# A change to a kernel

A Trainium2 kernel in raw Bass. Each change is traced through the code before it is run; then its result is given, and at the end why.

## The inputs

From the reference program:

~~~python
D_MODEL = 2048
BATCH = 1
SEQ = 256
DEPTH = 1
DEC_BATCH = 8
DEC_SEQ = 8
PAST_LEN = 2048
PAGE_SIZE = 128
MIX_WIDTH = D_MODEL
POOL_WIDTH = MIX_WIDTH // 2
POOL_WINDOWS = (2, 4, 8, 16)
POOL_GROUP = POOL_WIDTH // len(POOL_WINDOWS)
POOL_BUF = max(POOL_WINDOWS) - 1
RWKV_WIDTH = MIX_WIDTH - POOL_WIDTH
HEAD_DIM = 64
N_HEADS = RWKV_WIDTH // HEAD_DIM
DECAY_LORA = 64
AAA_LORA = 64
GATE_LORA = 160
SHIFT_WIDTH = 3 * RWKV_WIDTH + DECAY_LORA + AAA_LORA + GATE_LORA
PROJ_WIDTH = POOL_WIDTH + SHIFT_WIDTH
LNX_EPS = 64e-5
RMS_EPS = 1e-6
N_EXPERTS = 16
N_EXPERT_GROUPS = 4
EXPERTS_PER_GROUP = N_EXPERTS // N_EXPERT_GROUPS
TOP_K = 2
GROUP_SCORE_K = 2
D_EXPERT = D_MODEL // 2
MOE_BLOCK = 128
kernel_name = "hybrid_pool_rwkv7_moe_adaln_step"
~~~

The reference program's inputs, by name, type and shape:

~~~text
x_prompt: float32 [1, 256, 2048]
x_sample: float32 [8, 8, 2048]
state_wkv: float32 [1, 8, 16, 64, 64]
state_pool: float32 [1, 8, 15, 1024]
state_shift: float32 [1, 8, 3360]
c_prompt: float32 [1, 2048]
c_sample: float32 [8, 2048]
w_ada: float32 [1, 2048, 12288]
b_ada: float32 [1, 12288]
norm1_g: float32 [1, 2048]
norm2_g: float32 [1, 2048]
w_in: float32 [1, 2048, 4384]
w_pool: float32 [1, 4, 256, 256]
pool_scale: float32 [1, 1024]
mu_shift: float32 [1, 3360]
w0: float32 [1, 1024]
w2: float32 [1, 64, 1024]
a0: float32 [1, 1024]
a2: float32 [1, 64, 1024]
g2: float32 [1, 160, 1024]
k_k: float32 [1, 1024]
k_a: float32 [1, 1024]
r_k: float32 [1, 1024]
lnx_w: float32 [1, 1024]
lnx_b: float32 [1, 1024]
w_out: float32 [1, 2048, 2048]
w_router: float32 [2048, 16]
b_router: float32 [16]
w_gate: float32 [1, 16, 2048, 1024]
w_up: float32 [1, 16, 2048, 1024]
w_down: float32 [1, 16, 1024, 2048]
final_g: float32 [2048]
~~~

## The kernel

This version passes the check below. Parts that the changes do not touch are left out, as marked.

~~~python
from contextlib import ExitStack
import concourse.bass as bass
from concourse import mybir
from concourse.alu_op_type import AluOpType as ALU
ACT = mybir.ActivationFunctionType
AX = mybir.AxisListType
F32 = mybir.dt.float32
I32 = mybir.dt.int32
U32 = mybir.dt.uint32
P = 128
D = 2048
KT = D // P
NP_TOK, NB, NL = 256, 8, 8
T = NP_TOK + NB * NL
TILES = [(0, 128), (128, 128), (256, 64)]
# ... lines 16 to 24 left out
C = 64
# ... lines 26 to 43 left out
def at(first, n=1):
    return slice(first, first + n) if isinstance(first, int) else bass.ds(first, n)
def earlier(eng, sem, turns, each=1):
    if not isinstance(turns, int) or turns > 0:
        eng.wait_ge(sem, turns * each)
# ... lines 49 to 70 left out
def build(nc, A, O):
    ctx = ExitStack()
    with ctx:
# ... lines 74 to 80 left out
        PS = ctx.enter_context(nc.psum_tensor("PS", [P, 8, 512], F32))
        ident = sb("ident", [P, P])
        eps = sb("eps", [P, 2])
        PT = sb("PT", [P, P])
# ... lines 85 to 113 left out
        past_pe, past_ve, past_pool = (sem(n) for n in "past_pe past_ve past_pool".split())
# ... lines 115 to 122 left out
def phase_a(nc, A, O, sb, sem, sc, G):
    PS, ident, eps, PT, bT, adaT, silT = (G[k] for k in "PS ident eps PT bT adaT silT".split())
    hT, wbuf, abuf, sprevT, spT, onesb, onesd, asum = (G[k] for k in "hT wbuf abuf sprevT spT onesb onesd asum".split())
    w_in, w_ada4, ld_w, ld_wide, wide, wo = (G[k] for k in "w_in w_ada4 ld_w ld_wide wide wo".split())
    part = [v.rearrange("p k n -> p (k n)")[:, 0:UNIT].rearrange("p (k n) -> p k n", k=4)
            for v in (abuf[:, 0], abuf[:, 1], G["catT"])]
    with ExitStack() as es:
        x = sb("x_a", [P, 3, D], scope=sc)
        junk = sb("junk", [P, D], scope=sc)
        crow = sb("crow", [NC9, D], scope=sc)
# ... lines 133 to 141 left out
        ld_c, ld_s, ld_p, ld_b, ld_pool = (sem(n, sc) for n in "ld_c ld_s ld_p ld_b ld_pool".split())
        ld_a = [sem(f"ld_a{j}", sc) for j in range(3)]
        hlo_ok, w1_done = (sem(n, sc) for n in "hlo_ok w1_done".split())
        id_ready, prow_zero, cs_ready = (sem(n, sc) for n in "id_ready prow_zero cs_ready".split())
        t_par, t_c, t_s, t_pool, t_x, x_evac, ada_mm, ada_used = (
            sem(n, sc) for n in "t_par t_c t_s t_pool t_x x_evac ada_mm ada_used".split())
        ada_copied, ada_red, par_ev, c_ev, sq_done, sqrt_done, xs_done, gp_seq, ve_seq, sil_a, x_evac2 = (
            sem(n, sc) for n in "ada_copied ada_red par_ev c_ev sq_done sqrt_done xs_done gp_seq ve_seq sil_a x_evac2".split())
        block = es.enter_context(nc.Block())
        @block.sync
        def _(sp):
# ... lines 153 to 162 left out
            rows = [("mu_shift", 0, 0, 24)] + [(n, 24 + 8 * k, 0, 8) for k, n in enumerate(
# ... lines 164 to 180 left out
        def _(act):
            for i, (t0, n) in enumerate(TILES):
# ... lines 183 to 190 left out
            for i, (t0, n) in enumerate(TILES):
# ... lines 192 to 196 left out
            for i, (t0, n) in enumerate(TILES):
                nc.scalar.activation(ss2[0:n, i:i + 1], ss[0:n, i:i + 1], ACT.Sqrt, bias=eps[0:n, 0:1],
                                     scale=1.0 / D).then_inc(sqrt_done, 1)
            for k in range(0, KT, 2):
                act.wait_ge(t_x, k + 1)
                nc.scalar.copy(hT[:, k, :], PS[:, 4 + k % 4, 0:T]).then_inc(x_evac, 1)
        @block.gpsimd
        def _(pool):
            nc.gpsimd.memset(eps[:, 0:1], RMS_EPS)
            nc.gpsimd.memset(eps[:, 1:2], LNX_EPS).then_inc(gp_seq, 1)
            nc.gpsimd.memset(ident[:, :], 0.0).then_inc(gp_seq, 1)
            pool.wait_ge(gp_seq, 2)
            nc.gpsimd.affine_select(out=ident[:, :], in_=ident[:, :], compare_op=ALU.not_equal, fill=1.0, base=0,
# ... lines 210 to 217 left out
        def _(pe):
            pe.wait_ge(id_ready, 1)
            pe.wait_ge(cs_ready, 1)
            for k in range(KT):
                m = nc.tensor.transpose(PS[:, 0, k * NC9:(k + 1) * NC9], crow[:, k * P:(k + 1) * P],
                                        ident[0:NC9, 0:NC9])
# ... lines 224 to 236 left out
            def turn(i):
                pe.wait_ge(ada_copied, i + 1)
                ada_turn(nc, PS[:, 3, :], asum, ident).then_inc(ada_mm, 1)
# ... lines 240 to 255 left out
            nc.tensor.transpose(PS[:, 1, 0:NROW], prow[0:NROW, :], ident[0:NROW, 0:NROW])
            pe.wait_ge(ld_b, 16)
            nc.tensor.transpose(PS[:, 1, P:P + NADA], brow[:, :], ident[0:NADA, 0:NADA]).then_inc(t_par, 1)
            pe.wait_ge(ld_s, 16)
            for j in range(27):
                n = min(P, SH - j * P)
                m = nc.tensor.transpose(PS[0:n, 2, j * NB:(j + 1) * NB], srow[:, j * P:j * P + n],
                                        ident[0:NB, 0:NB])
            m.then_inc(t_s, 1)
            pe.wait_ge(ld_pool, 16)
            for j in range(8):
                m = nc.tensor.transpose(PS[:, 4 + j // 4, (j % 4) * 120:(j % 4) * 120 + 120],
                                        poolrow[:, j * P:(j + 1) * P], ident[0:120, 0:120])
# ... lines 269 to 275 left out
            for k in range(KT):
                if k >= 4:
                    pe.wait_ge((x_evac, x_evac2)[k % 2], k // 2 - 1)
                for i, (t0, n) in enumerate(TILES):
                    m = nc.tensor.transpose(PS[:, 4 + k % 4, t0:t0 + n], x[0:n, i, k * P:(k + 1) * P],
                                            ident[0:n, 0:n])
# ... lines 282 to 292 left out
        def _(ve):
# ... lines 294 to 305 left out
            def ada_store(i):
# ... lines 307 to 312 left out
                rows = slice(GROUPS[i], GROUPS[i] + 8)
# ... lines 314 to 336 left out
            for i, (t0, n) in enumerate(TILES):
# ... lines 338 to 340 left out
            for i, (t0, n) in enumerate(TILES):
# ... lines 342 to 345 left out
            scales(slice(0, 8))
# ... lines 347 to 353 left out
            modulate(nc, ve, o, hT, gs, adaT[:, SH_A:SH_A + KT, :], done=hlo_ok, ks=(0, 4))
            ada_copy(2)
            ada_store(2)
            scales(slice(8, 16))
# ... lines 358 to 365 left out
def ada_turn(nc, psum, asum, ident):
    for m_ in range(4):
        m = nc.tensor.transpose(psum[:, m_ * P:(m_ + 1) * P], asum[:, m_ * P:(m_ + 1) * P], ident[:, :])
# ... lines 369 to 373 left out
def modulate(nc, ve, o, hT, gs, sh, here=None, done=None, ks=range(0, KT, 4)):
    for k0 in ks:
# ... lines 376 to 394 left out
def phase_b(nc, A, O, sb, sem, sc, G):
    PS, ident, eps, PT, bT, adaT, silT, catT = (G[k] for k in "PS ident eps PT bT adaT silT catT".split())
    hT, wbuf, abuf, sprevT, spT, onesb, onesd, asum = (
        G[k] for k in "hT wbuf abuf sprevT spT onesb onesd asum".split())
    w_in, w_ada, ld_w, ld_wide, wide, wo = (G[k] for k in "w_in w_ada ld_w ld_wide wide wo".split())
# ... lines 400 to 402 left out
    with ExitStack() as es:
        t = lambda name, shape, dt=F32: sb(name, shape, dt, scope=sc)
        s = lambda names: [sem(n, None if n in ("ld_lora", "ld_sraw", "out_w", "out_p") else sc)
                           for n in names.split()]
        EW = EXT + NB * EXTS
        sraw, s0t, sfin, sout = (t(n, [P, NB, C]) for n in "sraw s0t sfin sout".split())
# ... lines 409 to 414 left out
        kk, rn, ka, k2, rk, bv, tb, yw = (t(n, [P, T]) for n in "kk rn ka k2 rk bv tb yw".split())
# ... lines 416 to 428 left out
        sg, aa, gg, cs, cse = (t(n, [P, T]) for n in "sg aa gg cs cse".split())
        cx = ka
        mrow, mcol, mx = (v[:, 0:P].bitcast(I32) for v in (cs, gg, sg))
        lam, ilam, lame = (t(n, [P, T]) for n in "lam ilam lame".split())
# ... lines 433 to 439 left out
        abd, invt, zbd = (t(n, [P, NCH, 2, C]) for n in "abd invt zbd".split())
        inv = t("inv", [P, NCH, C])
        mask_a, gs_, sgy, a4 = (G[n] for n in "mask_a gs_ sgy a4".split())
# ... lines 443 to 450 left out
        (t_s0, s0_ev, l_q, l_a, l_g, lev, z_ev, z_done, pc_ok, t_ss, sq_ok, ss_ev, t_bs, rk_ok, bs_ev, bk_ok,
# ... lines 452 to 454 left out
         sh_ev, out_p, mix_ev, ptok_ev, ext_ok, ext_used, lzs_ok, lora_ok) = s(
            "t_s0 s0_ev l_q l_a l_g lev z_ev z_done pc_ok t_ss sq_ok ss_ev t_bs rk_ok bs_ev bk_ok "
# ... lines 457 to 468 left out
        half = [slice(C * h, C * h + C) for h in range(2)]
        cut = lambda x_: x_.rearrange("p (c t) -> p c t", t=C)
        def mix_out(act, g):
            act.wait_ge(t_pool, g + 1)
            for m_ in range(2):
                m = nc.scalar.activation(catT[:, 2 * g + m_, :], W[2 + m_][:, 0:T], ACT.Copy,
                                         scale=PT[:, R_PS + 2 * g + m_:R_PS + 2 * g + m_ + 1])
            m.then_inc(mix_ev, 1)
        def masks(ve, o):
            ve.wait_ge(k_iota, 6)
            tt, ts = nc.vector.tensor_tensor, nc.vector.tensor_scalar
# ... lines 480 to 483 left out
            o.did(ts(mf[:, :], mx[:, :], float(NL), None, ALU.is_lt))
# ... lines 485 to 488 left out
            for n in range(6):
                o.settle()
                o.did(ts(mf[:, 0:C], mx[:, 0:C], float(2 ** n), None, ALU.is_ge))
                o.did(ts(mg[:, 0:C], mx[:, 0:C], float(2 ** (n + 1)), None, ALU.is_lt))
# ... lines 493 to 498 left out
                o.did(ts(mg[:, 0:C], mask_p[:, 0:C], -1.0, 1.0, ALU.mult, ALU.add))
# ... lines 500 to 502 left out
            o.did(ts(bmask[:, :], bmask_i[:, :], 0.0, None, ALU.is_ge))
            o.did(ts(mg[:, 0:NB], bmask_i[:, :], float(NL), None, ALU.is_lt))
# ... lines 505 to 541 left out
        def _(pool):
            for x_ in (ext, rmask):
                nc.gpsimd.memset(x_ if x_ is ext else x_[:], 1.0 if x_ is rmask else 0.0).then_inc(p_own, 1)
            for g, w in enumerate(WIN):
# ... lines 546 to 564 left out
            for r in half:
                nc.gpsimd.tensor_copy(ident2[r, :], ident[r, r]).then_inc(p_own, 1)
                pool.wait_ge(p_own, 15 + (r is half[1]))
# ... lines 568 to 580 left out
            def pair(i, last):
# ... lines 582 to 586 left out
                for h, r in enumerate(half):
# ... lines 588 to 597 left out
                pool.wait_ge(sq_ok, i + 1)
# ... lines 599 to 635 left out
        def _(pe):
            def project(j, k, i):
# ... lines 638 to 640 left out
                for r in half:
# ... lines 642 to 645 left out
            def mixed(j, k, i):
# ... lines 647 to 651 left out
                for r in half:
# ... lines 653 to 662 left out
            def last_rows(q):
# ... lines 664 to 666 left out
                nc.tensor.transpose(PS[:, 3, (q % 4) * P:(q % 4 + 1) * P], plast[:, q % 2, :], ident[:, :]).then_inc(t_pt, 1)
# ... lines 668 to 717 left out
            def turn(i, ch):
                pe.wait_ge(a_cp, 2 * i + ch + 1)
                ada_turn(nc, PS[:, 3, :], asum, ident).then_inc(a_turn, 1)
            def pair(i, last):
# ... lines 722 to 732 left out
                for q in range(4):
                    m = nc.tensor.transpose(W[0][:, q * P:(q + 1) * P], sraw[:, 2 * q:2 * q + 2, :], ident[:, :])
# ... lines 735 to 742 left out
                pe.wait_ge(sq_ok, i + 1)
# ... lines 744 to 749 left out
                for c in range(NCH):
                    dst = W[1][:, c * P:(c + 1) * P] if c < 4 else W[3][:, P:2 * P]
                    m = nc.tensor.transpose(dst, vp[:, c * C:c * C + P], ident[:, :])
# ... lines 753 to 756 left out
                for c in range(NCH):
                    dst = W[2][:, c * P:(c + 1) * P] if c < 4 else W[3][:, 0:P]
                    m = nc.tensor.transpose(dst, bk[:, c].rearrange("p x t -> p (x t)"), ident[:, :])
# ... lines 760 to 771 left out
                def each(bank, left, right, start, stop):
                    for c in range(NCH):
                        for h, r in enumerate(half):
# ... lines 775 to 797 left out
                for b in range(NB):
                    for h, r in enumerate(half):
# ... lines 800 to 803 left out
                each(2, lambda c, h: mm[:, c, h, 1, :], lambda c, h: uv[:, c, half[h]], True, False)
                pe.wait_ge(sg_ev, i + 1)
                for h, r in enumerate(half):
                    m = nc.tensor.matmul(W[2][r, 4 * C:5 * C], sgy[:, 1, :], ident[:, r], start=False, stop=False,
                                         skip_group_check=True)
                m.then_inc(t_g, 1)
                for h, r in enumerate(half):
                    nc.tensor.matmul(W[3][r, 4 * C:5 * C], ident[:, r], sgy[:, 0, :], start=True, stop=False,
# ... lines 812 to 814 left out
                for c in range(4):
                    now = (0, 4) if c == 0 else (c,)
                    if c:
                        pe.wait_ge(st_ok, 4 * i + c)
                        for h, r in enumerate(half):
# ... lines 820 to 822 left out
                        for h, r in enumerate(half):
# ... lines 824 to 827 left out
                    for x_ in now:
                        for h, r in enumerate(half):
# ... lines 830 to 838 left out
                    for h, r in enumerate(half):
# ... lines 840 to 842 left out
                    for x_ in now:
                        for h, r in enumerate(half):
# ... lines 845 to 853 left out
                for h, r in enumerate(half):
# ... lines 855 to 867 left out
                nc.tensor.transpose(W[2][0:C, 0:P], st[:, :], ident[:, :])
                for q in range(4):
                    m = nc.tensor.transpose(W[1][:, q * P:(q + 1) * P], sfin[:, 2 * q:2 * q + 2, :], ident[:, :])
# ... lines 871 to 880 left out
            for j in range(27):
# ... lines 882 to 885 left out
                m = nc.tensor.transpose(PS[0:NC9, 3 + r // 4, (r % 4) * P:(r % 4) * P + n], zlast[0:n, j, :],
                                        ident[0:n, 0:n])
            m.then_inc(t_sh, 1)
        @block.scalar
        def _(act):
            act.wait_ge(k_zero, 1)
            for q in range(8):
# ... lines 893 to 898 left out
                nc.scalar.copy(ext_prompt(ext), bank[:, 0:NP_TOK])
                nc.scalar.copy(ext_sample(ext, 0, BUF), spT[:, q, :].rearrange("p (b l) -> p b l", l=BUF))
                nc.scalar.copy(ext_sample(ext), bank[:, NP_TOK:T].rearrange("p (b l) -> p b l", l=NL)
# ... lines 902 to 904 left out
                nc.scalar.copy(plast[:, q % 2, :], bank[:, T - P:T]).then_inc(pool_in, 1)
                act.wait_ge(pool_in, q + 1)
                act.sem_inc(pre_ev, 1)
                if q == 5:
                    act.wait_ge(t_pt, 4)
                    nc.scalar.copy(ptok[:, :], PS[:, 3, :]).then_inc(ptok_ev, 1)
# ... lines 911 to 915 left out
            nc.scalar.copy(ptok[:, :], PS[:, 3, :]).then_inc(ptok_ev, 1)
# ... lines 917 to 922 left out
            def pair(i, last):
                earlier(act, zl_ok, i)
                for j in (1, 0, 2):
                    act.wait_ge(wu[j], UBASE[j] + 1 + i)
                    nc.scalar.copy(z3[:, j, 1:1 + NP_TOK], PS[:, j, 0:NP_TOK])
                    nc.scalar.copy(z3[:, j, 1 + NP_TOK:ZW].rearrange("p (b l) -> p b l", l=ZS)[:, :, 1:ZS],
# ... lines 929 to 932 left out
                for b in range(2):
                    for h in range(2):
                        m = nc.scalar.copy(s0[C * h:C * h + C, :, b, :], w0[C * b:C * b + C, :, h, :])
# ... lines 936 to 944 left out
                nc.scalar.copy(gg[:, :], W[3][:, 0:T]).then_inc(lev, 1)
# ... lines 946 to 948 left out
                nc.scalar.activation(rn[:, :], rn[:, :], ACT.Exp, scale=-0.5).then_inc(ss_ev, 1)
                act.wait_ge(cs_ok, i + 1)
                nc.scalar.activation(ilam[:, :], cs[:, :], ACT.Exp, scale=DECAY).then_inc(e_ok, 1)
                nc.scalar.activation(lam[:, :], cs[:, :], ACT.Exp, scale=-DECAY).then_inc(e_ok, 1)
                act.wait_ge(cse_ok, i + 1)
                nc.scalar.activation(lame[:, :], cx[:, :], ACT.Exp, scale=-DECAY).then_inc(e_ok, 1)
                act.wait_ge(t_vt, i + 1)
                for h, r in enumerate(half):
                    v = half[1 - h]
                    nc.scalar.copy(uv[v, 0:4, r], W[1].rearrange("p (c j) -> p c j", j=P)[v, :, r])
                    m = nc.scalar.copy(uv[v, 4, r], W[3][v, P + C * h:P + C * h + C])
# ... lines 960 to 962 left out
                nc.scalar.copy(asum[:, :], PS[:, 3, :]).then_inc(a_cp, 1)
                act.wait_ge(t_tok, i + 1)
                nc.scalar.copy(bkt[:, :, :].rearrange("p c j -> p (c j)"), span(2, 5 * P)).then_inc(tok_ev, 1)
                for n in range(1, LEVELS + 1):
                    act.wait_ge(t_z, 6 * i + n + 1)
                    for h, r in enumerate(half):
                        m = nc.scalar.copy(zbd[r, :, h, :], cut(W[3][r, 0:T]))
                    m.then_inc(z_cp, 1)
                act.wait_ge(t_sg, i + 1)
                nc.scalar.copy(sgy[:, :, :].rearrange("p x t -> p (x t)"), W[3][:, 0:P]).then_inc(sg_ev, 1)
                for c in range(4):
                    now = slice(0, 5, 4) if c == 0 else slice(c, c + 1)
                    act.wait_ge(t_g, 4 * i + c + 1)
                    nc.scalar.copy(gs_[:, now, :], cut(W[2][:, 0:T])[:, now, :]).then_inc(g_ev, 1)
                    act.wait_ge(t_u, 4 * i + c + 1)
                    nc.scalar.copy(uv[half[1], now, half[1]], cut(W[0][:, 0:T])[half[1], now, :]).then_inc(u_ev2, 1)
                    if c == 1:
                        act.wait_ge(a_half, 4 * i + 4)
                        act.wait_ge(a_turn, 2 * i + 1)
                        nc.scalar.copy(asum[:, :], PS[:, 3, :]).then_inc(a_cp, 1)
                act.wait_ge(t_y, i + 1)
                nc.scalar.copy(yw[:, :], W[3][:, 0:T]).then_inc(yt_ev, 1)
# ... lines 985 to 987 left out
                nc.scalar.activation(cse[:, :], cse[:, :], ACT.Exp, scale=-0.5).then_inc(vr_ev, 1)
                act.wait_ge(t_so, i + 1)
                earlier(act, out_w, i, 80)
                nc.scalar.copy(pout[:, :], W[2][0:C, 0:P]).then_inc(so_ev, 1)
                nc.scalar.copy(sout[:, :, :].rearrange("p b j -> p (b j)"), W[1]).then_inc(so_ev, 1)
# ... lines 993 to 999 left out
            nc.scalar.copy(shrow[:, 0:16 * P], PS[0:NC9, 3:7, :].rearrange("p b n -> p (b n)")).then_inc(sh_ev, 1)
            act.wait_ge(t_sh, 2)
            nc.scalar.copy(shrow[:, 16 * P:27 * P], PS[0:NC9, 3:6, :].rearrange("p b n -> p (b n)")[:, 0:11 * P]
                           ).then_inc(sh_ev, 1)
        @block.vector
        def _(ve):
            o = Order(ve, v_own)
            modulate(nc, ve, o, hT, G["gs"], adaT[:, SH_A:SH_A + KT, :], done=h_ok, ks=(8, 12))
# ... lines 1008 to 1031 left out
            for r, (slot, count, b, n, dst) in enumerate(((1, 1, 2, P, lwa), (2, 1, 4, P, lg1), (0, 2, 5, 32, lg2))):
# ... lines 1033 to 1056 left out
            def pair(i, last):
# ... lines 1058 to 1066 left out
                def shifted(j, dst, r=slice(0, P)):
# ... lines 1068 to 1072 left out
                differ(slice(1, 2))
# ... lines 1074 to 1077 left out
                nc.vector.tensor_tensor(tb[:, :], kk[:, :], kk[:, :], ALU.mult).then_inc(sq_ok, 1)
                ve.wait_ge(z_ev, 3 * i + 3)
                differ(slice(0, 3, 2))
                shifted(0, zr[:, :])
                shifted(2, vp[0:C, C:C + T], half[0])
                shifted(2, vp[C:P, 0:T], half[1])
# ... lines 1084 to 1096 left out
                for h, r in enumerate(half):
# ... lines 1098 to 1103 left out
                for h in range(2):
                    r_ = slice(C * h, C * h + C)
# ... lines 1106 to 1117 left out
                for h, r in enumerate(half):
# ... lines 1119 to 1125 left out
                for h, r in enumerate(half):
# ... lines 1127 to 1137 left out
                for n in range(1, LEVELS + 1):
# ... lines 1139 to 1142 left out
                    for h, r in enumerate(half):
# ... lines 1144 to 1158 left out
                for c in range(4):
                    now = slice(0, 5, 4) if c == 0 else slice(c, c + 1)
# ... lines 1161 to 1214 left out
def phase_mix(nc, A, O, sb, sem, G):
    PS, ident, eps, PT, adaT, catT, ring, wo, w_out, s_wo, past_pe, past_pool, ld_w = (
        G[k] for k in "PS ident eps PT adaT catT ring wo w_out s_wo past_pe past_pool ld_w".split())
    x2 = sb("x2", [P, 3, D])
    h2 = sb("h2", [P, 3, D])
    chosen, scores, sel, wts, dest = (sb(n, [P, 3, NE]) for n in "chosen scores sel wts dest".split())
    d01 = sb("d01", [P, 2, 3])
    w01 = sb("w01", [P, 2, 3])
    bei = sb("bei", [1, 64], I32)
    odd, npair = sb("odd", [1, 16]), sb("npair", [1, 2])
    slotf, slotw = sb("slotf", [P, SLOT]), sb("slotw", [P, SLOT])
    pick = sb("pick", [P, 3, SLOT])
    pick2 = sb("pick2", [P, 3, SLOT])
    ss4 = sb("ss4", [P, 3, 4])
    ssq = sb("ssq", [P, 8])
    cat = catT[:, :, :].rearrange("p k t -> p (k t)")
# ... lines 1231 to 1244 stand in the diff
    w_up = A["w_up"][0].rearrange("e (q p k) n -> e q p (k n)", q=4, p=P)
    w_down = A["w_down"][0].rearrange("e (q p k) n -> e q p (k n)", q=4, p=P)
    def load_unit(eng, e, u):
        src = (w_gate, w_up)[u % 2][at(e), u // 2] if u < 8 else w_down[at(e), u - 8]
        eng.dma_start(ring[:, (u % 6) * UNIT:(u % 6 + 1) * UNIT], src.rearrange("e p n -> p (e n)")).then_inc(ld_e[u % 6], 16)
    def unit(u, n):
        return ring[:, (u % 6) * UNIT:(u % 6 + 1) * UNIT].rearrange("p (k n) -> p k n", n=n)
    def gather(pe, b):
        pe.wait_ge(pick_ok, b + 1)
        for c in range(4):
            for i in range(3):
                m = nc.tensor.matmul(PS[C * (c % 2):C * (c % 2) + C, 4 + c // 2, :], pick[:, i, :],
                                     h2[:, i, 512 * c:512 * c + 512], start=(i == 0), stop=(i == 2),
                                     skip_group_check=True)
        m.then_inc(t_pk, 1)
    def picks(ve, b):
# ... lines 1261 to 1263 left out
        ts_.then_inc(p2, 1)
        ve.wait_ge(p2, 2 * b + 1)
# ... lines 1266 to 1270 left out
        nc.vector.tensor_scalar(slotf[:, :], slotf[:, :], float(SLOT), None, ALU.add).then_inc(p2, 1)
        ve.wait_ge(p2, 2 * b + 2)
# ... lines 1273 to 1278 left out
    gtr = mg[:, :, :].rearrange("p k t -> p (k t)")[:, 0:D]
# ... lines 1280 to 1302 left out
    HB, SB = (4, 5, 2, 3, 7, 1, 4, 5), (6, 0)
    BY_ACT = (0, 2, 4, 5, 7)
    with nc.Block() as block:
        @block.sync
        def _(sp):
            for i, (t0, n) in enumerate(TILES):
                src = A["x_prompt"][0, t0:t0 + n] if i < 2 else A["x_sample"].rearrange("b l d -> (b l) d")
                sp.dma_start(x2[0:n, i, :], src).then_inc(s_x, 16)
            sp.dma_start(browt[:, :], A["b_router"].partition_broadcast(P)).then_inc(s_br, 16)
            sp.wait_ge(rz, 1)
# ... lines 1313 to 1324 left out
        def _(pool):
            n_ = [0]
            def own(ins):
                n_[0] += 1
                ins.then_inc(k_own, 1)
                pool.wait_ge(k_own, n_[0])
            own(nc.gpsimd.memset(wrt[:, :, :], 0.0))
            pool.sem_inc(rz, 1)
# ... lines 1333 to 1336 left out
            own(nc.gpsimd.memset(h2[C:P, 2, :], 0.0))
# ... lines 1338 to 1360 left out
        def _(pe):
            def product(g, j):
# ... lines 1363 to 1365 left out
                if isinstance(g, int) and g == 0 and j < 3:
                    for h in range(2):
                        r = slice(64 * h, 64 * h + 64)
# ... lines 1369 to 1374 left out
            def back(g):
                pe.wait_ge(gated, 4 * g + 4)
                pe.wait_ge(x2_ok, g + 1)
                for j in range(4):
                    for i, (t0, n) in enumerate(TILES):
                        m = nc.tensor.transpose(PS[0:n, 4 + i, j * P:(j + 1) * P], gated_tile[:, j, t0:t0 + n],
                                                ident[:, :])
                m.then_inc(t_back, 1)
            for k in range(KT):
                m = nc.tensor.transpose(PS[0:NC9, 4 + k // 4, (k % 4) * P:(k % 4 + 1) * P], adaT[:, GT_M + k, :],
                                        ident[:, :])
            m.then_inc(t_gt, 1)
            for j in range(4):
                product(0, j)
            pe.wait_ge(gt_ev, 1)
            with pe.Fori(1, 4) as g:
                product(g, 0)
                back(g - 1)
                for j in range(1, 4):
                    product(g, j)
            back(3)
            pe.wait_ge(p_own, 2)
            for q in range(8):
                if q >= 5:
# ... lines 1399 to 1413 stand in the diff
                    pe.wait_ge(h_ev, 1)
# ... lines 1415 to 1422 stand in the diff
                m.then_inc(t_h, 1)
            pe.wait_ge(s_rt, 16)
            for k in range(KT):
                if k % 8 == 0:
                    pe.wait_ge(hs_ev, 2 * (k // 8) + 2)
                    pe.wait_ge(h_ev, (2, 5)[k // 8])
                    pe.wait_ge(h_ev2, (2, 3)[k // 8])
                g = k % 4
# ... lines 1431 to 1434 left out
            for i, (t0, n) in enumerate(TILES):
                m = nc.tensor.transpose(PS[0:n, 7, i * P:(i + 1) * P], rlg[:, t0:t0 + n], ident[:, :])
            m.then_inc(t_lg, 1)
            def rows_back(q):
                i, (t0, n), c = q % 3, TILES[q % 3], q // 3
                if q >= 6:
                    pe.wait_ge(hb_ev, q - 5)
                for j in range(4):
                    m = nc.tensor.transpose(PS[0:n, 1 + q % 6, j * P:(j + 1) * P], mg[:, 4 * c + j, t0:t0 + n],
                                            ident[:, :])
# ... lines 1445 to 1460 left out
        def _(act):
            act.wait_ge(t_gt, 1)
            act.wait_ge(p_own, 1)
            nc.scalar.copy(gtr[0:NC9, :], PS[0:NC9, 4:8, :].rearrange("p c n -> p (c n)")).then_inc(gt_ev, 1)
            nc.scalar.activation(ssq[:, 3:4], eps[:, 0:1], ACT.Sqrt)
            for g in range(4):
                act.wait_ge(x2_ok, g + 2)
                for i, (t0, n) in enumerate(TILES):
                    m = nc.scalar.activation(h2[0:n, i, 512 * g:512 * g + 512], x2[0:n, i, 512 * g:512 * g + 512],
                                             ACT.Square, accum_out=ss4[0:n, i, g:g + 1])
                m.then_inc(ss_ok, 1)
            def gates(q):
                act.wait_ge(t_gm, q + 1)
                nc.scalar.copy(gtm[:, q // 4, 512 * (q % 4):512 * (q % 4) + 512], PS[:, GB[q % 5], :]).then_inc(gm_ev, 1)
            for q in (0, 2):
                gates(q)
# ... lines 1477 to 1483 stand in the diff
            for kp in BY_ACT:
                act.wait_ge(t_h, kp + 1)
                for k in (2 * kp, 2 * kp + 1):
                    m = nc.scalar.activation(mg[:, k, 0:NP_TOK], PS[:, HB[kp], k % 2 * NP_TOK:(k % 2 + 1) * NP_TOK],
                                             ACT.Identity, scale=gs2[:, k, 0:1], bias=adaT[:, SH_M + k, 0:1])
                m.then_inc(h_ev, 1)
            nc.scalar.activation(ssq[:, 7:8], eps[:, 0:1], ACT.Sigmoid)
            act.wait_ge(t_rt, 1)
            nc.scalar.copy(rlg, PS[:, 6, 0:T]).then_inc(rt_ev, 1)
            act.wait_ge(lg_ok, 1)
            for i, (t0, n) in enumerate(TILES):
                m = nc.scalar.activation(scores[0:n, i, :], logit[0:n, i, :], ACT.Sigmoid)
            m.then_inc(sc_ok, 1)
            for q in range(12):
                i, (t0, n), c = q % 3, TILES[q % 3], q // 3
                act.wait_ge(t_hb, q + 1)
                nc.scalar.copy(h2[0:n, i, 512 * c:512 * c + 512], PS[0:n, 1 + q % 6, :]).then_inc(hb_ev, 1)
        @block.vector
        def _(ve):
            o = Order(ve, o_own)
            tt, ts = nc.vector.tensor_tensor, nc.vector.tensor_scalar
# ... lines 1505 to 1518 left out
            def add(g):
                ve.wait_ge(t_back, g + 1)
                for i, (t0, n) in enumerate(TILES):
                    xs = x2[0:n, i, at(g * 512, 512)]
                    m = nc.vector.tensor_tensor(xs, xs, PS[0:n, 4 + i, :], ALU.add)
# ... lines 1524 to 1531 left out
            step(ts(gs2[:, :, :], adaT[:, SC_M:SC_M + KT, :], 1.0, None, ALU.add))
            step(tt(gs2[:, :, :], gs2[:, :, :], PT[:, R_G2:R_G2 + KT].unsqueeze(2).broadcast_to([P, KT, NC9]), ALU.mult))
            ve.sem_inc(gs_ok, 1)
            def gates(q):
                ve.wait_ge(t_gm, q + 1)
                nc.vector.tensor_copy(gtm[:, q // 4, 512 * (q % 4):512 * (q % 4) + 512], PS[:, GB[q % 5], :]
                                      ).then_inc(gm_ev2, 1)
            def turned(kp):
                ve.wait_ge(t_h, kp + 1)
                for k in (2 * kp, 2 * kp + 1):
                    m = nc.vector.tensor_scalar(mg[:, k, 0:NP_TOK], PS[:, HB[kp], k % 2 * NP_TOK:(k % 2 + 1) * NP_TOK],
# ... lines 1543 to 1549 stand in the diff
                tt(each, PS[:, SB[half], :].rearrange("p (k b l) -> p k b l", b=NB, l=NL), spread(gs2[:, ks, 1:NC9]),
                   ALU.mult).then_inc(hs_ev, 1)
                ve.wait_ge(hs_ev, 2 * half + 1)
                tt(each, each, spread(adaT[:, SH_M + 8 * half:SH_M + 8 * half + 8, 1:NC9]), ALU.add).then_inc(hs_ev, 1)
            for q in (1, 3):
                gates(q)
            ve.wait_ge(p_own, 1)
            ve.wait_ge(ss_ok, 4)
            nc.vector.tensor_reduce(ssq[:, 0:3], ss4[:, :, :], AX.X, ALU.add).then_inc(sd_ok, 1)
# ... lines 1559 to 1574 stand in the diff
                    logit[0:n, i0:i1, :], PS[0:n, 7, i0 * P:i1 * P].rearrange("p (i g e) -> p i e g", g=4, e=32)
                    [:, :, 0:NE, :], AX.X, ALU.add)
            m.then_inc(lg_ok, 1)
            ve.wait_ge(sc_ok, 1)
            ve.wait_ge(s_br, 16)
            step(tt(sel[:, :, :], scores[:, :, :], browt[:, :].unsqueeze(1).broadcast_to([P, 3, NE]), ALU.add))
            s4 = sel[:, :, :].rearrange("p i (g e) -> p (i g) e", e=EPG)
            rival = s4.unsqueeze(2).broadcast_to([P, 12, EPG, EPG])
            mine = s4.unsqueeze(3).broadcast_to([P, 12, EPG, EPG])
            for n, (a, b, op) in enumerate(((0, 1, ALU.max), (0, 1, ALU.min), (2, 3, ALU.max), (2, 3, ALU.min))):
# ... lines 1585 to 1619 left out
            step(ts(small[:, 2, :], small[:, 2, :], 1e-37, None, ALU.max))
# ... lines 1621 to 1629 left out
            step(ts(nb[:, 2, :], nb[:, 2, :], float(SLOT), None, ALU.mult))
# ... lines 1631 to 1641 left out
            o.did(ts(d01[:, 0, :], d01[:, 0, :], big, None, ALU.add))
            o.did(ts(d01[:, 1, :], d01[:, 1, :], -1.0, None, ALU.add))
# ... lines 1644 to 1656 left out
            o.did(ts(npair[:, 0:1], npair[:, 1:2], 2.0, None, ALU.mult))
            o.did(ts(bef[:, :], bef[:, :], float(NE - 1), None, ALU.min))
# ... lines 1659 to 1665 left out
    with ExitStack() as es:
        t = lambda name, shape: sb(name, shape, scope=es)
        xs = t("xs", [P, 2, 512])
# ... lines 1669 to 1674 left out
        ysb = t("ysb", [P, 4, 512])
        tmp = t("tmp", [P, 2, 512])
        fg = h2[:, 0, :]
        block = es.enter_context(nc.Block())
        blocks = lambda eng: eng.value_load(bei[0:1, 32:33], min_val=NE, max_val=MAXB + 1)
        pairs = lambda eng: eng.value_load(bei[0:1, 33:34], min_val=NE // 2, max_val=(MAXB + 1) // 2)
        side = [slice(C * h, C * h + C) for h in range(2)]
        back = [(i, t0, n, c) for i, (t0, n) in enumerate(TILES) for c in range(4)]
# ... lines 1683 to 1688 stand in the diff
            n = blocks(sp)
            for u in range(6, 12):
                sp.wait_ge(used[u % 6], 1)
                load_unit(sp, 0, u)
            with sp.Fori(1, n) as b:
                e = sp.value_load(bei[0:1, bass.ds(b, 1)], min_val=0, max_val=NE - 1)
                for u in range(12):
                    sp.wait_ge(used[u % 6], 2 * b + u // 6)
# ... lines 1697 to 1699 left out
            sp.wait_ge(s_fin, 1)
            sp.dma_start(O["y_sample"].rearrange("b l d -> (b l) d"), x2[0:C, 2, :]).then_inc(y_out, 16)
            sp.wait_ge(s_fin, 2)
            sp.dma_start(O["y_prompt"][0, 0:P], x2[:, 0, :]).then_inc(y_out, 16)
            for h in range(2):
                sp.wait_ge(s_fin, 3 + h)
                sp.dma_start(O["y_prompt"][0, P:2 * P, h * D // 2:(h + 1) * D // 2],
                             x2[:, 1, h * D // 2:(h + 1) * D // 2]).then_inc(y_out, 16)
            sp.wait_ge(y_out, 64)
        @block.tensor
        def _(pe):
            n = pairs(pe)
            def gather_turn(b):
                pe.wait_ge(xs_ev, b + 1)
                for q in range(2):
                    for m_ in range(4):
                        m = nc.tensor.transpose(PS[:, 6 + q, m_ * P:(m_ + 1) * P], xs[:, q, m_:512:4], ident[:, :])
                m.then_inc(t_xt, 1)
            def send_back(j, r):
                i, t0, n_, c = back[r]
                if r == 0:
                    pe.wait_ge(dn_ev, j * 2)
                    pe.wait_ge(pw_ev, j * 2)
                pe.wait_ge(sc_ev, NBK * j + r + 1)
                nc.tensor.matmul(PS[0:n_, 2 + r % 2, :], pwt[:, t0:t0 + n_], ysb[:, c, :], start=True,
                                 stop=True).then_inc(t_sc, 1)
            def experts(j, h):
# ... lines 1727 to 1729 left out
                for q in range(4):
                    for u in (2 * q, 2 * q + 1):
                        pe.wait_ge(ld_e[u % 6], 32 * b + 16 * (u // 6) + 16)
                    for k in range(4):
                        for c in range(2):
                            for g in range(2):
# ... lines 1736 to 1739 left out
                                if k == 3 and c == 1:
                                    m.then_inc(used[(2 * q + g) % 6], 1)
                        if 1 <= 4 * q + k <= NBK and h == 0 and not isinstance(j, int):
                            send_back(j, 4 * q + k - 1)
                if h == 1:
                    pe.wait_ge(dn_ev, b)
# ... lines 1746 to 1748 left out
                for f in range(FT):
                    m = nc.tensor.transpose(PS[:, 3, f * SLOT:(f + 1) * SLOT],
                                            sgt[:, 256 * (f // 2) + f % 2:256 * (f // 2) + 256:2], ident[0:SLOT, 0:SLOT])
# ... lines 1752 to 1754 left out
                pe.wait_ge(sc_ev, NBK * j + NBK + 2)
                pe.sem_inc(past_pe, 1)
                for i in range(3):
                    m = nc.tensor.matmul(PS[side[h], 2, i * P:(i + 1) * P], pw[:, 0, i, :], ident[:, :],
# ... lines 1759 to 1762 left out
                for q in range(4):
                    u = 8 + q
                    pe.wait_ge(ld_e[u % 6], 32 * b + 32)
                    for k in range(2):
                        for c in range(4):
                            m = nc.tensor.matmul(PS[C * (c % 2):C * (c % 2) + C, 4 + c // 2, :], att[:, 2 * q + k, :],
                                                 unit(u, D)[:, k, 512 * c:512 * c + 512],
                                                 start=(q == 0 and k == 0), stop=(q == 3 and k == 1),
                                                 skip_group_check=True)
                    m.then_inc(used[u % 6], 1)
            pe.sem_inc(t_sc, NBK)
            pe.wait_ge(xs0_ev, 1)
            gather_turn(0)
            pe.wait_ge(xt0_ev, 1)
# ... lines 1777 to 1781 left out
            pe.wait_ge(dn_ev, n * 2)
            pe.wait_ge(pw_ev, n * 2)
            pe.wait_ge(xt_ev, n * 2 + 1)
            for r, (i, t0, n_, c) in enumerate(last):
                if r == 4:
                    pe.wait_ge(yg_ok, 3)
                if 6 <= r < 10:
                    pe.wait_ge(sc_ev, n * NBK + r - 3)
                elif r >= 10:
                    pe.wait_ge(xd_ok, r - 9)
                nc.tensor.matmul(PS[0:n_, LB[r % 6], :], pwt[:, t0:t0 + n_], (ysb if i == 2 else ysg)[:, c, :], start=True,
                                 stop=True).then_inc(t_sc, 1)
        @block.scalar
        def _(act):
            n = pairs(act)
            def gather_out(b):
                act.wait_ge(t_pk, b + 1)
                nc.scalar.copy(xs[:, 0, :], PS[:, 4, :])
                nc.scalar.copy(xs[:, 1, :], PS[:, 5, :]).then_inc(xs_ev, 1)
            def experts(j, h):
                b = j * 2 + h
                act.wait_ge(used[7 % 6], 2 * b + 2)
                earlier(act, t_at, b)
                nc.scalar.activation(sgt[:, :], PS[0:C, 0:2, :].rearrange("p c n -> p (c n)"), ACT.Sigmoid
                                     ).then_inc(up_ev, 1)
                nc.scalar.copy(ups[:, :], PS[C:P, 0:2, :].rearrange("p c n -> p (c n)")).then_inc(up_ev, 1)
                gather_out(b + 1)
                act.wait_ge(t_at, b + 1)
                nc.scalar.copy(att[:, :, :].rearrange("p f s -> p (f s)"), PS[:, 3, :]).then_inc(at_ev, 1)
                act.wait_ge(t_pw, b + 1)
                act.wait_ge(t_sc, NBK * j + NBK)
# ... lines 1813 to 1820 stand in the diff
            nc.scalar.copy(xt[:, 8:16, :].rearrange("p (h m) s -> p m h s", h=2),
                           PS[:, 7, :].rearrange("p (m h s) -> p m h s", m=4, h=2)).then_inc(xt0_ev, 1)
            experts(0, 0)
            experts(0, 1)
            with act.Fori(1, n) as j:
                experts(j, 0)
                experts(j, 1)
            nc.scalar.activation(ssq[:, 7:8], eps[:, 0:1], ACT.Sqrt)
            for r, (i, t0, n_, c) in enumerate(last):
                if i == 2:
                    act.wait_ge(x_ok, n * NBK + r + 3)
                else:
                    act.wait_ge(xd_ok, r - 3)
                nc.scalar.activation(h2[0:n_, 1, 512 * c:512 * c + 512], x2[0:n_, i, 512 * c:512 * c + 512], ACT.Square,
                                     accum_out=ss4[0:n_, i, c:c + 1]).then_inc(sq_ok, 1)
                if c == 3:
                    act.wait_ge(f_own, r // 4 + 1)
                    nc.scalar.activation(ssq[0:n_, 4 + i:5 + i], ssq[0:n_, i:i + 1], ACT.Sqrt, bias=eps[0:n_, 0:1],
                                         scale=1.0 / D).then_inc(a_own, 1)
        @block.vector
        def _(ve):
# ... lines 1842 to 1848 left out
            def gated(b, r):
                i, t0, n_, c = back[r]
                ve.wait_ge(t_sc, NBK * b + r + 1)
                ve.wait_ge(x_ok, NBK * b + r + 1)
                nc.vector.tensor_tensor(tmp[0:n_, r % 2, :], PS[0:n_, 2 + r % 2, :],
                                        gtm[0:n_, i // 2, 512 * c:512 * c + 512], ALU.mult).then_inc(sc_ev, 1)
            def experts(j, h):
                b = j * 2 + h
                picks(ve, b + 1)
                if h == 0 and not isinstance(j, int):
                    for r in range(NBK):
# ... lines 1860 to 1868 left out
            ve.sem_inc(sc_ev, 2 + NBK)
            ve.wait_ge(t_pk, 1)
            nc.vector.tensor_copy(xs[:, 1, :], PS[:, 5, :]).then_inc(xs0_ev, 1)
# ... lines 1872 to 1879 left out
            o = Order(ve, f_own)
            def squares(at_, i):
                n_ = TILES[i][1]
                ve.wait_ge(sq_ok, 4 * at_ + 4)
                o.did(nc.vector.tensor_reduce(ssq[0:n_, i:i + 1], ss4[0:n_, i, :], AX.X, ALU.add))
            def inverse(at_, i):
                n_ = TILES[i][1]
                ve.wait_ge(a_own, at_ + 1)
                nc.vector.reciprocal(ssq[0:n_, 4 + i:5 + i], ssq[0:n_, 4 + i:5 + i]).then_inc(fin_own, 1)
                ve.wait_ge(fin_own, at_ + 1)
            def finish(i, lo, hi):
                n_ = TILES[i][1]
                xx = x2[0:n_, i, lo:hi]
                nc.vector.scalar_tensor_tensor(out=xx, in0=xx, scalar=ssq[0:n_, 4 + i:5 + i], in1=fg[0:n_, lo:hi],
                                               op0=ALU.mult, op1=ALU.mult).then_inc(s_fin, 1)
# ... lines 1895 to 1909 stand in the diff
                    nc.vector.tensor_tensor(xx, xx, PS[0:n_, LB[r % 6], :], ALU.add).then_inc(xd_ok, 1)
                if r == 8:
                    squares(0, 2)
                if r == 9:
                    inverse(0, 2)
                    ve.wait_ge(s_fg, 16)
                    finish(2, 0, D)
                    squares(1, 0)
            inverse(1, 0)
            finish(0, 0, D)
            squares(2, 1)
            inverse(2, 1)
            for h in range(2):
                finish(1, h * D // 2, (h + 1) * D // 2)
        @block.gpsimd
        def _(pool):
            n = pairs(pool)
            pool.sem_inc(x_ok, 2 + NBK)
            def weights(b):
# ... lines 1929 to 1934 left out
                m.then_inc(w_own, 1)
                pool.wait_ge(w_own, 2 * b + 1)
# ... lines 1937 to 1939 left out
                nc.gpsimd.tensor_scalar(slotw[:, :], slotw[:, :], float(SLOT), None, ALU.add).then_inc(w_own, 1)
                pool.wait_ge(w_own, 2 * b + 2)
            def add(b, r):
                i, t0, n_, c = back[r]
                pool.wait_ge(sc_ev, NBK * b + r + 3)
                xx = x2[0:n_, i, 512 * c:512 * c + 512]
                nc.gpsimd.tensor_tensor(xx, xx, tmp[0:n_, r % 2, :], ALU.add).then_inc(x_ok, 1)
            weights(0)
            weights(1)
            with pool.Fori(1, n) as j:
                for r in range(NBK):
                    add(j, r)
                weights(j * 2)
                weights(j * 2 + 1)
            for r in range(4):
# ... lines 1955 to 1961 stand in the diff
OUTPUTS = [("y_prompt", (1, NP_TOK, D)), ("y_sample", (NB, NL, D)), ("wkv_p", (1, 1, RW // HD, HD, HD)),
           ("pool_p", (1, 1, BUF, PW)), ("shift_p", (1, 1, SH)), ("wkv_s", (1, NB, RW // HD, HD, HD)),
           ("pool_s", (1, NB, BUF, PW)), ("shift_s", (1, NB, SH))]
def kernel(**inputs):
    import numpy as np
    import concourse.bacc as bacc
    from concourse.bass_utils import run_bass_kernel_spmd
    nc = bacc.Bacc("TRN2", target_bir_lowering=False, num_devices=1)
# ... lines 1970 to 1975 left out
~~~

## The check

Each version is built for the chip and then run in the instruction-level simulator with its race detector on. The run must end, and the outputs must be finite and agree with the reference within bounds. A version can fail by a data race, a semaphore race, a deadlock, NaN or inf, wrong values, a read of memory that it has not written, or a refusal by the build. The simulator fills memory that was never written with NaN and refuses most reads of bytes that still belong to an earlier tile.

## Change 1, to the kernel above

~~~diff
--- before.py
+++ after.py
@@ -1231,14 +1231,14 @@
     gtm = cat[:, 0:2 * D].rearrange("p (v n) -> p v n", v=2)
     (s_x, s_br, s_rt, o_own, p_own, t_mix, u_wo, gated, t_back, x2_ok, ss_ok, sd_ok, xn_ok, t_h, h_ev, hm_ok, t_rt,
      rt_ev, t_lg, lg_ok, sc_ok, t_hb, hb_ev, ch_ok, t_pos, be_ok, k_own, a_own, s_fg, s_fin, y_out, t_gt, gt_ev,
-     t_gm, gm_ev, gm_ev2, rz, gs_ok, h_ev2, hs_ev) = (
+     t_gm, gm_ev, gm_ev2, rz, gs_ok, xn_ok2, t_hs, h_ev2, hs_ev) = (
         sem("m_" + n) for n in ("s_x s_br s_rt o_own p_own t_mix u_wo gated t_back x2_ok ss_ok sd_ok xn_ok t_h h_ev "
                                 "hm_ok t_rt rt_ev t_lg lg_ok sc_ok t_hb hb_ev ch_ok t_pos be_ok k_own a_own s_fg "
-                                "s_fin y_out t_gt gt_ev t_gm gm_ev gm_ev2 rz gs_ok h_ev2 hs_ev").split())
+                                "s_fin y_out t_gt gt_ev t_gm gm_ev gm_ev2 rz gs_ok xn_ok2 t_hs h_ev2 hs_ev").split())
     (pick_ok, t_pk, xs_ev, t_xt, xt_ev, act_ev, up_ev, gu_ok, t_at, at_ev, dn_ev, pw_ok, t_pw, pw_ev, t_sc, sc_ev,
-     x_ok, p2, w_own, sq_ok, f_own, fin_own, yg_ok, xd_ok, xs0_ev, xt0_ev) = (
+     x_ok, p2, w_own, sq_ok, f_own, fin_own, yg_ok, xd_ok, xs0_ev, xt0_ev, y_half) = (
         sem("e_" + n) for n in ("pick_ok t_pk xs_ev t_xt xt_ev act_ev up_ev gu_ok t_at at_ev dn_ev pw_ok t_pw pw_ev "
-                                "t_sc sc_ev x_ok p2 w_own sq_ok f_own fin_own yg_ok xd_ok xs0_ev xt0_ev").split())
+                                "t_sc sc_ev x_ok p2 w_own sq_ok f_own fin_own yg_ok xd_ok xs0_ev xt0_ev y_half").split())
     ld_e = [sem(f"ld_e{j}") for j in range(6)]
     used = [sem(f"used{j}") for j in range(6)]
     w_gate = A["w_gate"][0].rearrange("e (q p k) n -> e q p (k n)", q=4, p=P)
@@ -1399,15 +1399,23 @@
                     pe.wait_ge((gm_ev, gm_ev2)[(q - 5) % 2], (q - 5) // 2 + 1)
                 nc.tensor.matmul(PS[:, GB[q % 5], :], hot[:, q // 4, :], gtr[:, 512 * (q % 4):512 * (q % 4) + 512],
                                  start=True, stop=True).then_inc(t_gm, 1)
-            pe.wait_ge(xn_ok, 3)
             for kp in range(8):
+                if kp % 4 == 0:
+                    pe.wait_ge(xn_ok2, 2 * (kp // 4) + 2)
+                if kp == 4:
+                    pe.wait_ge(gm_ev, 4)
+                if kp % 4 == 0:
+                    for k in range(2 * kp, 2 * kp + 8):
+                        m = nc.tensor.transpose(PS[:, SB[k // 8], k % 8 * C:k % 8 * C + C], h2[0:C, 2, k * P:(k + 1) * P],
+                                                ident[0:C, 0:C])
+                    m.then_inc(t_hs, 1)
+                    pe.wait_ge(xn_ok, kp // 4 + 1)
                 if kp == 2:
                     pe.wait_ge(gm_ev2, 2)
                 elif kp == 3:
                     pe.wait_ge(gm_ev, 3)
                 elif kp == 4:
                     pe.wait_ge(gm_ev2, 3)
-                    pe.wait_ge(gm_ev, 4)
                 elif kp == 5:
                     pe.wait_ge(gm_ev2, 4)
                 elif kp == 6:
@@ -1415,8 +1423,6 @@
                 elif kp == 7:
                     pe.wait_ge(h_ev2, 1)
                 for k in (2 * kp, 2 * kp + 1):
-                    nc.tensor.transpose(PS[:, SB[k // 8], k % 8 * C:k % 8 * C + C], h2[0:C, 2, k * P:(k + 1) * P],
-                                        ident[0:C, 0:C])
                     for i in range(2):
                         m = nc.tensor.transpose(PS[:, HB[kp], k % 2 * NP_TOK + i * P:k % 2 * NP_TOK + (i + 1) * P],
                                                 h2[:, i, k * P:(k + 1) * P], ident[:, :])
@@ -1477,7 +1483,9 @@
             act.wait_ge(sd_ok, 1)
             nc.scalar.activation(ssq[:, 4:7], ssq[:, 0:3], ACT.Sqrt, bias=eps[:, 0:1], scale=1.0 / D).then_inc(ss_ok, 1)
             act.wait_ge(sd_ok, 2)
-            nc.scalar.activation(h2[:, 1, :], x2[:, 1, :], ACT.Copy, scale=ssq[:, 5:6]).then_inc(xn_ok, 1)
+            for h in range(2):
+                nc.scalar.activation(h2[:, 1, h * D // 2:(h + 1) * D // 2], x2[:, 1, h * D // 2:(h + 1) * D // 2],
+                                     ACT.Copy, scale=ssq[:, 5:6]).then_inc(xn_ok, 1)
             for q in (4, 6):
                 gates(q)
             act.wait_ge(gs_ok, 1)
@@ -1543,7 +1551,7 @@
                                                 gs2[:, k, 0:1], adaT[:, SH_M + k, 0:1], ALU.mult, ALU.add)
                 m.then_inc(h_ev2, 1)
             def samples(half):
-                ve.wait_ge(t_h, 4 * half + 4)
+                ve.wait_ge(t_hs, half + 1)
                 ks = slice(8 * half, 8 * half + 8)
                 each = mg[:, ks, NP_TOK:T].rearrange("p k (b l) -> p k b l", l=NL)
                 spread = lambda v: v.unsqueeze(3).broadcast_to([P, 8, NB, NL])
@@ -1559,16 +1567,17 @@
             ve.wait_ge(ss_ok, 5)
             nc.vector.reciprocal(ssq[:, 4:7], ssq[:, 4:7]).then_inc(sd_ok, 1)
             ve.wait_ge(sd_ok, 2)
-            for i in (0, 2):
-                n = TILES[i][1]
-                ts(h2[0:n, i, :], x2[0:n, i, :], ssq[0:n, 4 + i:5 + i], None, ALU.mult).then_inc(xn_ok, 1)
+            for h in range(2):
+                for i in (2, 0):
+                    n, ks = TILES[i][1], slice(h * D // 2, (h + 1) * D // 2)
+                    ts(h2[0:n, i, ks], x2[0:n, i, ks], ssq[0:n, 4 + i:5 + i], None, ALU.mult).then_inc(xn_ok2, 1)
             for q in (5, 7):
                 gates(q)
+            samples(0)
             turned(1)
             turned(3)
-            samples(0)
+            samples(1)
             turned(6)
-            samples(1)
             ve.wait_ge(t_lg, 1)
             for i0, i1, n in ((0, 2, P), (2, 3, C)):
                 m = nc.vector.tensor_reduce(
@@ -1683,6 +1692,7 @@
         NBK = len(back)
         last = [(i, *TILES[i], c) for i in (2, 0, 1) for c in range(4)]
         LB = (2, 3, 0, 1, 6, 7)
+        temps = (tmp[:, 0, :], tmp[:, 1, :], xs[:, 0, :], xs[:, 1, :])
         ysg = ring[:, 0:D].rearrange("p (c n) -> p c n", c=4)
         @block.sync
         def _(sp):
@@ -1813,8 +1823,7 @@
                 nc.scalar.copy(pwt[side[h], :], PS[side[h], 2, 0:T]).then_inc(pw_ev, 1)
                 act.wait_ge(used[11 % 6], 2 * b + 2)
                 for c in range(2):
-                    m = nc.scalar.copy(ysb[side[h], c::2, :], PS[side[c], 4:6, :])
-                m.then_inc(dn_ev, 1)
+                    nc.scalar.copy(ysb[side[h], c::2, :], PS[side[c], 4:6, :]).then_inc((y_half, dn_ev)[c], 1)
             act.wait_ge(t_pk, 1)
             nc.scalar.copy(xs[:, 0, :], PS[:, 4, :]).then_inc(xs_ev, 1)
             act.wait_ge(t_xt, 1)
@@ -1895,15 +1904,14 @@
             prompt = gtm[:, 0, :].rearrange("p (c n) -> p c n", c=4)
             ve.wait_ge(used[0], n * 4)
             nc.vector.tensor_tensor(ysg[side[0], :, :], ysb[side[0], :, :], prompt[side[0], :, :], ALU.mult).then_inc(yg_ok, 1)
-            ve.wait_ge(dn_ev, n * 2)
-            for c in range(2):
-                nc.vector.tensor_tensor(ysg[side[1], c::2, :], PS[side[c], 4:6, :], prompt[side[c], c::2, :], ALU.mult
+            for c, (landed, turns) in enumerate(((y_half, n * 2), (dn_ev, n * 2))):
+                ve.wait_ge(landed, turns)
+                nc.vector.tensor_tensor(ysg[side[1], c::2, :], ysb[side[1], c::2, :], prompt[side[1], c::2, :], ALU.mult
                                         ).then_inc(yg_ok, 1)
             for r, (i, t0, n_, c) in enumerate(last):
                 ve.wait_ge(t_sc, n * NBK + r + 1)
                 if i == 2:
-                    ve.wait_ge(x_ok, n * NBK + r + 1)
-                    nc.vector.tensor_tensor(tmp[0:n_, r % 2, :], PS[0:n_, LB[r % 6], :], gtm[0:n_, 1, 512 * c:512 * c + 512],
+                    nc.vector.tensor_tensor(temps[r][0:n_, :], PS[0:n_, LB[r % 6], :], gtm[0:n_, 1, 512 * c:512 * c + 512],
                                             ALU.mult).then_inc(sc_ev, 1)
                 else:
                     xx = x2[0:n_, i, 512 * c:512 * c + 512]
@@ -1955,7 +1963,7 @@
                 c = last[r][3]
                 pool.wait_ge(sc_ev, n * NBK + r + 3)
                 xx = x2[0:C, 2, 512 * c:512 * c + 512]
-                nc.gpsimd.tensor_tensor(xx, xx, tmp[0:C, r % 2, :], ALU.add).then_inc(x_ok, 1)
+                nc.gpsimd.tensor_tensor(xx, xx, temps[r][0:C, :], ALU.add).then_inc(x_ok, 1)
 INPUTS = ["x_prompt", "x_sample", "state_wkv", "state_pool", "state_shift", "c_prompt", "c_sample", "w_ada", "b_ada",
           "norm1_g", "norm2_g", "w_in", "w_pool", "pool_scale", "mu_shift", "w0", "w2", "a0", "a2", "g2", "k_k", "k_a",
           "r_k", "lnx_w", "lnx_b", "w_out", "w_router", "b_router", "w_gate", "w_up", "w_down", "final_g"]
~~~

### Trace

1. The hunks, in order.
- Names: adds `xn_ok2`, `t_hs` and `y_half`, at the same position in each tuple and its string.
- PE `kp` loop: the sample transposes (banks `SB` = 6, 0) move ahead of the prompt transposes, eight at a time. `xn_ok2`, `t_hs` and `xn_ok` are used, and `gm_ev` 4 moves up.
- ScalarE: `h2[:, 1]` is scaled in two halves, each incrementing `xn_ok`.
- VectorE: `h2` tiles 2 and 0 are scaled in halves on `xn_ok2`. `samples` waits on `t_hs` and is called earlier.
- `temps`: two halves of `tmp`, two of `xs`.
- ScalarE experts: the first `ysb` copy increments `y_half`, the second `dn_ev`.
- VectorE tail: `ysg` comes from `ysb` instead of PSUM. The `x_ok` wait goes, and `temps[r]` is written.
- Pool tail: reads `temps[r]`.

2. `xn_ok2` counts. VectorE issues h=0: i=2, i=0; then h=1: i=2, i=0, giving 1, 2, 3, 4. PE at kp=0 waits for 2, so columns 0..1023 of tiles 2 and 0 are ready. Its transposes k=0..7 read columns 0..1023 of `h2[0:C, 2]`. It then waits for `xn_ok` 1, the first half of tile 1, and kp=0..3 read k=0..7 of tiles 0 and 1. At kp=4 it waits for `xn_ok2` 4 and `xn_ok` 2, covering k=8..15. Both waits match the last bytes read. The printed lines hold no other wait for `xn_ok` 3.

3. Is bank 6 free at kp=0? Earlier users are `back`, written by PE and read by `add`, and the `t_gt` banks, read before `gt_ev`. `xn_ok2` follows `ss_ok` 5, which follows the squares of all four `x2_ok` groups and ScalarE's `gates(0)` and `gates(2)`. VectorE's `gates(1)` and `gates(3)` precede it on its own FIFO queue. No later gate is shown to touch bank 6; the old code wrote it here under no gate wait either. Banks 4 and 5 of kp=0 and 1 follow from the same chain.

4. Is bank 0 free at kp=4, now that its transposes come before `pe.wait_ge(gm_ev2, 3)`? `GB` is left out. The waits narrow it: kp=2 (bank 2) takes `gm_ev2` 2, gate 3; kp=3 (bank 3) takes `gm_ev` 3, gate 4; kp=5 (bank 1) takes `gm_ev2` 4, gate 7. At kp=4, banks 7 and 0 share `gm_ev2` 3 (gate 5, `GB[0]`) and `gm_ev` 4 (gate 6, `GB[1]`). The new code keeps `gm_ev` 4 ahead of bank 0 and `gm_ev2` 3 ahead of bank 7, which is right if `GB[0]` = 7 and `GB[1]` = 0. Printed lines contradict nothing there, though the opposite assignment would collide. This stays a small residue.

5. Can the new order stall? VectorE: gates 5 and 7, `samples(0)` on `t_hs` 1, `turned(1)`, `turned(3)`, `samples(1)` on `t_hs` 2, `turned(6)`. PE reaches `t_hs` 1 with only `xn_ok2` 2, and `t_h` 4 with gates 3 and 4. Its kp=4 entry needs `xn_ok2` 4 and `gm_ev` 4, both available: ScalarE runs its halves and then gates 4 and 6. kp=6 needs `h_ev` 1 (kp=0 by ScalarE), and kp=7 needs `h_ev2` 1 from `turned(1)`, which stands before `samples(1)`. No cycle forms. The router's waits (`hs_ev` 2 and 4, `h_ev` 2 and 5, `h_ev2` 2 and 3) still name the same writers, since `hs_ev` runs 1, 2, 3, 4.

6. Do the earlier `samples` writes to `mg` hit live data? `gtr` is a view of `mg`, read by the gate matmuls. `t_hs` comes after all eight on PE, and the Trainium skill's TensorE page states that matmuls complete in program order. `gates(7)` has also seen `t_gm` 8. ScalarE writes `mg[:, k, 0:256]` alongside `samples`' columns 256..319, which are disjoint elements. The bank 6 read is ordered after its writes by `t_hs`, and the router's bank 6 write comes after `hs_ev` 2.

7. `y_half`: one increment per block over two blocks per pair, so 2n at the end, equal to the wait `n * 2`. `dn_ev` stays on the second copy, and ScalarE is strict FIFO, so PE's waits mean what they did. After `y_half` 2n VectorE reads rows 0, 2 of `ysb[side[1]]` while ScalarE may be writing rows 1, 3: disjoint. The last block has h=1, hence `side[1]`, so the data match the old PSUM values: copy c takes `PS[side[c], 4:6]` to rows c, c+2.

8. Does moving from `prompt[side[c]]` to `prompt[side[1]]` alter values? `gtm` slot 0 serves all 128 partitions of both prompt tiles, and there is one prompt sequence, so the gate row is equal on every partition. Inputs and output all start at partition 64, so no quadrant mismatch arises. `yg_ok` still reaches 1 + 2 = 3 for PE's r=4.

9. The removed `x_ok` wait is the sharpest question. Old r=0 needed n·NBK+1, meaning Pool's `add(n-1, 10)` had finished reading `tmp[:, 0]`; r=1 the same for add 11. `gated(n-1, 11)` itself demands only x_ok ≥ 12n, meaning adds 0..9. What now holds VectorE behind adds 10 and 11? Its remaining wait is `t_sc` n·NBK+r+1, from PE's final matmul, issued after `pe.wait_ge(pw_ev, n * 2)`. `pw_ev` 2n is ScalarE's copy after `t_pw` 2n, whose matmul reads the `pw` that Pool made in `weights(2n-1)`. Pool runs that after `add(j, r)` for all twelve r in trip j=n-1. The Trainium skill's PSUM page calls the GpSimd queue strict FIFO, and its GPSIMD page says completion needs all eight cores, each of which takes instructions in turn. The `pw_ok` wait is in left-out lines, but PE cannot properly read `pw` without it. So adds 10 and 11 finish first.

10. The other two temporaries, `xs[:, 0]` and `xs[:, 1]`: ScalarE's last `gather_out(2n)` precedes its final `pw_ev` and `dn_ev`, both awaited by PE. PE's `xs` transposes are earlier on its own queue, and `xt_ev` 2n+1 is awaited too. VectorE's r=2 and r=3 writes follow `t_sc`. All four temporaries are distinct, so there is no reuse.

11. Pool reads `temps[r]` after `sc_ev` n·NBK+r+3. Initial 2+NBK, plus (n-1)·NBK, plus r+1 gives exactly that. ScalarE's `x_ok` n·NBK+r+3 also matches. `temps` is SBUF, legal for Pool, and is defined after `tmp` and before the blocks.

12. No fault was followed to a failure. The riskiest new access is the final write of `tmp[:, 0]` without `x_ok`, closed by `pe.wait_ge(pw_ev, n * 2)` through Pool's `weights`. The unseen `GB` leaves some doubt over bank 0. The forecast is a pass.

Verdict before the run: it passes the check (chance of passing: 85 in 100).

### Result

The version passed the check. It also gave the right result on a Trainium2 chip.

## Why change 1 passed

A near version failed with a data race:

~~~text
PsumBankConflict: PSUM bank conflict (core 0): DVE READ(PS) and the earlier Activation READ(PS) both use PSUM bank 4, partitions 64-95, and nothing orders them: the earlier instruction is Activation instruction #638 and engine DVE is only synchronized with Activation instructions through #635.
Prior Instruction I-5839 : ACT TensorCopy out=[dt.float32@ysb_set+131584:[[2048, 64], [1024, 2], [1, 512]]] in=[dt.float32@PS_set+264192:[[4096, 64], [1, 1024]]]  update:S[e_dn_ev]++1
[cut]
~~~

From that version to this one:

~~~diff
--- before.py
+++ after.py
@@ -1237,7 +1237,7 @@
                                 "s_fin y_out t_gt gt_ev t_gm gm_ev gm_ev2 rz gs_ok xn_ok2 t_hs h_ev2 hs_ev").split())
     (pick_ok, t_pk, xs_ev, t_xt, xt_ev, act_ev, up_ev, gu_ok, t_at, at_ev, dn_ev, pw_ok, t_pw, pw_ev, t_sc, sc_ev,
-     x_ok, p2, w_own, sq_ok, f_own, fin_own, yg_ok, xd_ok, xs0_ev, xt0_ev) = (
+     x_ok, p2, w_own, sq_ok, f_own, fin_own, yg_ok, xd_ok, xs0_ev, xt0_ev, y_half) = (
         sem("e_" + n) for n in ("pick_ok t_pk xs_ev t_xt xt_ev act_ev up_ev gu_ok t_at at_ev dn_ev pw_ok t_pw pw_ev "
-                                "t_sc sc_ev x_ok p2 w_own sq_ok f_own fin_own yg_ok xd_ok xs0_ev xt0_ev").split())
+                                "t_sc sc_ev x_ok p2 w_own sq_ok f_own fin_own yg_ok xd_ok xs0_ev xt0_ev y_half").split())
     ld_e = [sem(f"ld_e{j}") for j in range(6)]
     used = [sem(f"used{j}") for j in range(6)]
@@ -1824,6 +1824,5 @@
                 act.wait_ge(used[11 % 6], 2 * b + 2)
                 for c in range(2):
-                    m = nc.scalar.copy(ysb[side[h], c::2, :], PS[side[c], 4:6, :])
-                m.then_inc(dn_ev, 1)
+                    nc.scalar.copy(ysb[side[h], c::2, :], PS[side[c], 4:6, :]).then_inc((y_half, dn_ev)[c], 1)
             act.wait_ge(t_pk, 1)
             nc.scalar.copy(xs[:, 0, :], PS[:, 4, :]).then_inc(xs_ev, 1)
@@ -1906,8 +1905,7 @@
             ve.wait_ge(used[0], n * 4)
             nc.vector.tensor_tensor(ysg[side[0], :, :], ysb[side[0], :, :], prompt[side[0], :, :], ALU.mult).then_inc(yg_ok, 1)
-            ve.wait_ge(used[5], n * 4)
-            ve.wait_ge(x_ok, n * NBK + 2)
-            for c in (1, 0):
-                nc.vector.tensor_tensor(ysg[side[1], c::2, :], PS[side[c], 4:6, :], prompt[side[c], c::2, :], ALU.mult
+            for c, (landed, turns) in enumerate(((y_half, n * 2), (dn_ev, n * 2))):
+                ve.wait_ge(landed, turns)
+                nc.vector.tensor_tensor(ysg[side[1], c::2, :], ysb[side[1], c::2, :], prompt[side[1], c::2, :], ALU.mult
                                         ).then_inc(yg_ok, 1)
             for r, (i, t0, n_, c) in enumerate(last):
~~~

The place most easily broken is the final scaling of `ysg[side[1]]`. The old tail waited for `dn_ev` at `n * 2`, then read `PS[side[c], 4:6, :]`. The new version reads `ysb[side[1], c::2, :]`, the SBUF copy, so VectorE no longer touches banks 4 and 5 there. Each half has its own completion signal: `.then_inc((y_half, dn_ev)[c], 1)` against `ve.wait_ge(landed, turns)` with `n * 2`. Each semaphore gains one per expert block, two per pair, so the last increment is required. While VectorE reads rows 0 and 2, ScalarE may write rows 1 and 3, which are other bytes.

The near version read PSUM after `ve.wait_ge(used[5], n * 4)`, a TensorE signal, and `x_ok`. Neither follows ScalarE's copies. Its message names the c=1 copy, the one with `update:S[e_dn_ev]++1`: it reads partitions from 64 of bank 4, and its loop took `(1, 0)`, so VectorE read that bank and those partitions first, unordered. The PSUM page gives the rule: two engines on one bank and quadrant collide, read against read included. In the kernel before the change, `ve.wait_ge(dn_ev, n * 2)` protected that PSUM read.

The trace in hindsight. Step 7 decided it, with step 10 clearing the `xs` slots and step 9 the removed `x_ok` wait. Step 4 rested on the left-out `GB` and left bank 0 open; the pass settles that for this build, and the trace's guess about `GB` remains unprinted. Step 9 also leaned on the left-out `pw_ok` wait and on part of `weights`; the pass shows that adds 10 and 11 are ordered, though not by which unseen line. Step 7 checked bytes in `ysb` but did not say that leaving PSUM also removes the bank conflict with ScalarE's copies, which is what the near version met.

To carry over. When a late PSUM read is moved earlier or its wait replaced, check that the new wait follows every other engine's access to that bank and quadrant, reads included; a TensorE signal does not cover ScalarE's copy unless TensorE has waited for that copy before it.
